# A change to a kernel

A Trainium2 kernel in raw Bass. Each change is traced through the code before it is run; then its result is given, and at the end why.

## The inputs

From the reference program:

~~~python
D_MODEL = 1024
BATCH = 1
SEQ = 256
DEPTH = 1
DEC_BATCH = 8
DEC_SEQ = 4
PAST_LEN = 2048
PAGE_SIZE = 128
D_RNN = D_MODEL
N_GATE_BLOCKS = 8
GATE_BLOCK = D_RNN // N_GATE_BLOCKS
CONV_A_WIDTH = 4
RG_C = 8.0
D_CONF = D_MODEL
CONF_WIDTH = 31
N_EXPERTS = 32
TOP_K = 4
D_EXPERT = D_MODEL
SWIGLU_LIMIT = 7.0
SWIGLU_ALPHA = 1.702
EPS = 1e-6
D_IN = D_RNN + 2 * D_CONF + 2 * D_MODEL
kernel_name = 'hawk_conformer_moe_parallel_step'
_drawn_inputs = setup_inputs
def setup_inputs(seed: int = 0) -> dict:
    key = jax.random.key(seed)
    ks = jax.random.split(key, 40)
    f32 = jnp.float32
    nrm = lambda k, shape, s: jax.random.normal(k, shape, f32) * s
    L = DEPTH
    lam_u = jax.random.uniform(ks[10], (L, D_RNN), f32, minval=0.9, maxval=0.999)
    lam_s = lam_u ** (1.0 / RG_C)
    return {
        'x_prompt': nrm(ks[0], (BATCH, SEQ, D_MODEL), 1.0),
        'x_sample': nrm(ks[1], (DEC_BATCH, DEC_SEQ, D_MODEL), 1.0),
        'state_conv_a': nrm(ks[2], (L, DEC_BATCH, CONV_A_WIDTH - 1, D_RNN), 1.0),
        'state_h': nrm(ks[3], (L, DEC_BATCH, D_RNN), 0.5),
        'state_conf': nrm(ks[4], (L, DEC_BATCH, CONF_WIDTH - 1, D_CONF), 0.5),
        'g_mix': 1.0 + nrm(ks[5], (L, D_MODEL), 0.02),
        'w_in': nrm(ks[6], (L, D_MODEL, D_IN), D_MODEL ** -0.5),
        'w_conv_a': nrm(ks[7], (L, CONV_A_WIDTH, D_RNN), CONV_A_WIDTH ** -0.5),
        'b_conv_a': nrm(ks[8], (L, D_RNN), 0.02),
        'w_rg_a': nrm(ks[9], (L, N_GATE_BLOCKS, GATE_BLOCK, GATE_BLOCK), GATE_BLOCK ** -0.5),
        'b_rg_a': nrm(ks[11], (L, D_RNN), 0.02),
        'w_rg_x': nrm(ks[12], (L, N_GATE_BLOCKS, GATE_BLOCK, GATE_BLOCK), GATE_BLOCK ** -0.5),
        'b_rg_x': nrm(ks[13], (L, D_RNN), 0.02),
        'rg_lambda': jnp.log(lam_s) - jnp.log1p(-lam_s),
        'w_conf_dw': nrm(ks[14], (L, CONF_WIDTH, D_CONF), CONF_WIDTH ** -0.5),
        'b_conf_dw': nrm(ks[15], (L, D_CONF), 0.02),
        'g_conf_ln': 1.0 + nrm(ks[16], (L, D_CONF), 0.02),
        'b_conf_ln': nrm(ks[17], (L, D_CONF), 0.02),
        'w_conf_pw': nrm(ks[18], (L, D_CONF, D_MODEL), D_CONF ** -0.5),
        'b_conf_pw': nrm(ks[19], (L, D_MODEL), 0.02),
        'w_out': nrm(ks[20], (L, D_MODEL, D_MODEL), D_MODEL ** -0.5),
        'g_ffn': 1.0 + nrm(ks[21], (L, D_MODEL), 0.02),
        'w_router': nrm(ks[22], (L, D_MODEL, N_EXPERTS), D_MODEL ** -0.5),
        'b_router': nrm(ks[23], (L, N_EXPERTS), 0.01),
        'w_gate': nrm(ks[24], (L, N_EXPERTS, D_MODEL, D_EXPERT), D_MODEL ** -0.5),
        'b_gate': nrm(ks[25], (L, N_EXPERTS, D_EXPERT), 0.02),
        'w_up': nrm(ks[26], (L, N_EXPERTS, D_MODEL, D_EXPERT), D_MODEL ** -0.5),
        'b_up': nrm(ks[27], (L, N_EXPERTS, D_EXPERT), 0.02),
        'w_down': nrm(ks[28], (L, N_EXPERTS, D_EXPERT, D_MODEL), D_EXPERT ** -0.5),
        'b_down': nrm(ks[29], (L, N_EXPERTS, D_MODEL), 0.02),
        'g_final': 1.0 + nrm(ks[30], (D_MODEL,), 0.02),
    }
def setup_inputs(seed=0):
    import zlib
    import numpy as np
    out = dict(_drawn_inputs(seed))
    spreads = {}
    factors = {'b_rg_a': 12.833,
     'b_conf_ln': 3.131,
     'b_router': 3.109,
     'b_gate': 6.605,
     'b_up': 8.0,
     'b_down': 6.285,
     'g_final': 21.28,
     'b_rg_x': 5.056}
    for name, (base, spread) in spreads.items():
        noise = np.random.default_rng([zlib.crc32(name.encode()), seed]).standard_normal(out[name].shape)
        drawn = base * np.exp(spread * noise) if base else spread * noise
        out[name] = __import__('jax').numpy.asarray(drawn.astype(out[name].dtype))
    for name, factor in factors.items():
        out[name] = (out[name] * factor).astype(out[name].dtype)
    return out
~~~

## The kernel

This version passes the check below. Parts that the changes do not touch are left out, as marked.

~~~python
from contextlib import ExitStack
import numpy as np
import concourse.bass as bass
from concourse import mybir
from concourse.alu_op_type import AluOpType as ALU
ACT = mybir.ActivationFunctionType
F32 = mybir.dt.float32
BF16 = mybir.dt.bfloat16
I32 = mybir.dt.int32
AX_X = mybir.AxisListType.X
P = 128
D = 1024
NT = D // P
T_P = 256
SEQS, STEPS = 8, 4
T_S = SEQS * STEPS
T = T_P + T_S
TILES = 3
T_PAD = TILES * P
KA, KC = 4, 31
HA, HC = KA - 1, KC - 1
E = 32
CAP = 64
# ... lines 24 to 26 left out
W_DW, W_CA, B_CA, B_RA, B_RX, LAM, B_DW, G_LN, B_LN, B_PW = 0, 31, 35, 36, 37, 38, 39, 40, 41, 42
# ... lines 28 to 34 left out
BK_GU, BK_D, BK_X, BK_SEL, BK_HT, BK_OUT = 0, 2, 3, 4, 5, 6
BANKS = 7
# ... lines 37 to 65 left out
def build(nc, A, O):
    with ExitStack() as ctx:
        def sb(name, shape, dt=F32):
            return ctx.enter_context(nc.sbuf_tensor(name, shape, dt))
        def sem(name):
            return ctx.enter_context(nc.semaphore(name))
        ring = sb("ring", [P, SLOTS, SLOT])
        acc = sb("acc", [P, TILES, D])
# ... lines 74 to 79 left out
        ident = sb("ident", [P, P])
        ones = sb("ones", [P, P])
        slot_no = sb("slot_no", [P, CAP])
        bias_rows = sb("bias_rows", [P, E], BF16)
        bias = sb("bias", [P, 3, D], BF16)
# ... lines 85 to 87 left out
        ones_h = sb("ones_h", [P, P], BF16)
        h0 = sb("h0", [P, NT, SEQS])
        stat = sb("stat", [P, 8 * TILES])
# ... lines 91 to 96 left out
        rank = sb("rank", [P, TILES, E])
# ... lines 98 to 101 left out
        ws = sb("ws", [P, WS])
        at = [0]
        def take(words):
            at[0] += words
            assert at[0] <= WS, at
            return ws[:, at[0] - words:at[0]]
# ... lines 108 to 130 left out
        mt = by_tile(ig_w)
# ... lines 132 to 146 left out
        at[0] = 0
        h_tok = take(SLOT)[:, 0:TILES * D].rearrange("p (i d) -> p i d", i=TILES)
        h_cm_w = take(NT * T_PAD)
        h_cm = h_cm_w.rearrange("p (k t) -> p k t", k=NT)
        spare = ws[:, 0:SLOT]
        g_fin = ws[:, SLOT:SLOT + D]
        w_rg_w = w_rg[:].rearrange("p m c n -> p (m c n)")
        h_split = take(3 * 2 * D // 2).bitcast(BF16).rearrange("p (s i d) -> p s i d", s=3, i=2)
        h_rows = take(D // 2).bitcast(BF16)
        x_e = take(2 * NT * CAP).rearrange("p (k b s) -> p k b s", b=2, k=NT)
        hid_t_w = take(2 * NT * CAP)
        hid_t = hid_t_w.rearrange("p (b k q s) -> p b k q s", b=2, k=KQ, q=2)
        st_h = hid_t_w[:, 0:D]
        h_rest = hid_t_w[:, 0:D]
        y_e = take(D)
        first_gu = ws[:, at[0]:at[0] + SLOT]
        g_e = take(512)
        sig_e = take(512)
        u_e = take(512)
# ... lines 166 to 173 stand in the diff
        early_down += [spare[:, k * D:(k + 1) * D] for k in range(4)]
        ps = ctx.enter_context(nc.psum_tensor("ps", [P, 8, 512], F32))
        def bank(j):
            return ps[:, j % BANKS, :]
        conv_ps = ps[:, BANKS, :].rearrange("p (n t) -> p n t", n=2)
        inv_ps = ps[:, BANKS, 0:T]
# ... lines 180 to 184 left out
        s_gain = sem("g_mix_loaded")
# ... lines 186 to 189 left out
        s_zrow = sem("spare_rows_cleared")
# ... lines 191 to 196 left out
        filled = sem("psum_filled")
# ... lines 198 to 204 left out
        s_sq = sem("squares_summed")
# ... lines 206 to 228 left out
        s_sil = sem("silu_gate_ready")
        s_s = sem("silu_ready")
        s_m = sem("merged_ready")
        s_rep = sem("sample_rows_repeated")
        s_hn = sem("h_factor_ready")
        s_split = sem("h_parts_cast")
# ... lines 235 to 240 stand in the diff
        s_cnt = sem("counts_ready")
        s_sel = sem("selections_ready")
        s_selw = sem("weighted_selections_ready")
        s_pick = sem("gate_up_bias_picks_ready")
        s_pickd = sem("down_bias_picks_ready")
        s_xg = sem("piece_inputs_gathered")
        s_xe = sem("piece_inputs_in_sbuf")
# ... lines 248 to 280 left out
        def cols(t):
            return slice(t // KQ * 512 + t % KQ, (t // KQ + 1) * 512, KQ)
# ... lines 283 to 314 left out
        def more_pieces(eng, most, piece, before=None, after=None):
# ... lines 316 to 328 left out
        with nc.Block() as block:
            @block.sync
            def _(sp):
                for i in range(2):
                    sp.dma_start(acc[:, i, :], A["x_prompt"][0, i * P:(i + 1) * P, :]).then_inc(s_x[i], 16)
                for n in range(MIX_CHUNKS):
# ... lines 335 to 339 left out
                    if n == 4:
# ... lines 341 to 344 left out
                        sp.dma_start(b_rt[:], A["b_router"].to_broadcast([P, E])).then_inc(s_rt, 16)
                        sp.dma_start(g_ffn[:].rearrange("p (q k) -> p q k", q=2),
                                     A["g_ffn"][0].rearrange("(q p k) -> p q k", q=2, k=KQ)).then_inc(s_rt, 16)
                    if n >= SLOTS:
                        sp.wait_ge(filled, JOB[LAST_FILL[n - SLOTS]] + 1)
                    for h in range(2):
# ... lines 351 to 358 left out
                        else:
                            dst = slot_half(n, h).rearrange("p (k n) -> p k n", k=4)
                            cols = slice((n - 12) * 512, (n - 11) * 512)
                            sp.dma_start(dst, w_out[:, 4 * h:4 * h + 4, cols]).then_inc(landed[n % SLOTS], 16)
                def load(e, m, slot, kind, q):
                    if type(m) is int and m < SLOTS:
                        sp.wait_ge(filled, JOB[LAST_FILL[MIX_CHUNKS - SLOTS + m]] + 1)
# ... lines 366 to 373 left out
                def load_early(k):
                    sp.dma_start(early_down[k], w_down[EARLY, k // KQ, :, k % KQ * D:(k % KQ + 1) * D]).then_inc(s_early, 16)
# ... lines 376 to 381 left out
                sp.wait_ge(filled, JOB["i7"] + 1)
# ... lines 383 to 387 left out
                sp.wait_ge(filled, JOB["gb7"] + 1)
# ... lines 389 to 394 left out
                sp.wait_ge(filled, JOB["ho1"] + 1)
# ... lines 396 to 399 left out
                sp.wait_ge(filled, JOB["out11"] + 1)
                load_gu(1, 2)
                sp.wait_ge(filled, JOB["logits1"] + 1)
# ... lines 403 to 435 left out
            def _(pool):
                pool.memset(ident[:], 0.0).then_inc(s_seed, 1)
                pool.memset(tri[:], 1.0).then_inc(s_seed, 1)
                pool.memset(ones[:], 1.0 / D).then_inc(s_const, 1)
                pool.memset(ones_h[:], 1.0).then_inc(s_const, 1)
# ... lines 441 to 449 left out
                pool.tensor_tensor(cntf[:, 0:E], ident[:, 0:E], ident[:, E:2 * E], ALU.add).then_inc(s_seed, 1)
                pool.wait_ge(s_seed, 3)
                pool.tensor_tensor(bias_rows[:], cntf[:, 0:E], ident[:, 2 * E:3 * E], ALU.add).then_inc(s_const, 1)
# ... lines 453 to 462 left out
                def split_bias(m):
                    pool.wait_ge(s_bias[m], 48)
                    for s in range(3):
# ... lines 466 to 473 left out
                        pool.tensor_tensor(raw_bias[m][0:n, :], raw_bias[m][0:n, :], bias[0:n, m, :],
                                           ALU.subtract).then_inc(s_part, 1)
                        pool.wait_ge(s_part, 4 * m + 2 * s + 2)
                for c in range(0, NT, 2):
# ... lines 478 to 484 left out
                    if c == 0:
                        pool.wait_ge(empt_v, EV("par"))
                        pool.wait_ge(empt_a, EA("stc3"))
                        pool.wait_ge(filled, JOB["sta"] + 1)
# ... lines 489 to 528 left out
                pool.wait_ge(filled, JOB["logits1"] + 1)
                pool.dma_start(g_fin, A["g_final"].rearrange("(a d) -> a d", a=1).to_broadcast([P, D])).then_inc(s_gfin, 16)
                pool.wait_ge(s_store, N_STORES)
            @block.scalar
            def _(act):
                act.dma_start(acc[0:T_S, 2, :], flat(A["x_sample"])).then_inc(s_x[2], 16)
                act.dma_start(g_mix[:], A["g_mix"][0].rearrange("(p k) -> p k", k=NT)).then_inc(s_gain, 16)
                act.wait_ge(s_const, 1)
                act.activation(stat[:, 8 * TILES - 1:], ones[:, 0:1], ACT.Sqrt)
                def empty(name):
                    act.wait_ge(filled, JOB[name] + 1)
                    return bank(JOB[name])
                def square(i, dst, sums):
                    act.activation(dst, acc[:, i, :], ACT.Square, accum_out=stat[:, sums + i:sums + i + 1]).then_inc(s_sq, 1)
# ... lines 543 to 546 left out
                for i in range(TILES):
# ... lines 548 to 550 left out
                    if i:
                        act.wait_ge(s_sq, i)
# ... lines 553 to 555 left out
                act.copy(inv_all, inv_ps).then_inc(s_inv_sb, 1)
                for c in range(NT):
# ... lines 558 to 565 left out
                    if c == 0:
                        act.wait_ge(s_lam, 1)
                        act.activation(lamw[:, 1, :], lamw[:, 0, :], ACT.Exp, scale=-1.0).then_inc(s_lexp, 1)
                    if c == 1:
# ... lines 570 to 572 left out
                        act.copy(h0[:], z[:, :, SEQS * HA:]).then_inc(empt_a, 1)
# ... lines 574 to 593 left out
                for c in range(NT):
                    act.activation(v_sq[c], vc[:, c, :], ACT.Square).then_inc(s_sqv, 1)
# ... lines 596 to 598 left out
                def silu_gates(cs):
                    for c in cs:
                        act.activation(silu[c], vc[:, c, :], ACT.Sigmoid, scale=par[:, c, G_LN:G_LN + 1],
                                       bias=par[:, c, B_LN:B_LN + 1]).then_inc(s_sil, 1)
                def recurrent_gates(cs):
                    for c in cs:
                        act.activation(rt[:, c, :], empty(f"r{c}")[:, 0:T], ACT.Sigmoid,
                                       bias=par[:, c, B_RA:B_RA + 1]).then_inc(empt_a, 1)
                        act.activation(ig[:, c, :], empty(f"i{c}")[:, 0:T], ACT.Sigmoid,
                                       bias=par[:, c, B_RX:B_RX + 1]).then_inc(empt_a, 1)
# ... lines 609 to 612 left out
                for h in range(2):
                    act.copy(st_rows[0:N_NEW, h * 512:(h + 1) * 512], empty(f"st{h}")[0:N_NEW, :]).then_inc(empt_a, 1)
# ... lines 615 to 623 left out
                for h in range(2):
                    for c in range(4 * h, 4 * h + 4):
                        act.activation(aa[:, c, :], rt[:, c, :], ACT.Exp, scale=lamw[:, 4, c:c + 1]).then_inc(ord_a, 1)
                    act.wait_ge(ord_a, 4 * h + 4)
                    for c in range(4 * h, 4 * h + 4):
                        act.activation(rt[:, c, :], rt[:, c, :], ACT.Tanh, scale=lamw[:, 5, c:c + 1]).then_inc(s_aw, 1)
# ... lines 630 to 634 left out
                for h in range(2):
                    act.copy(st_h[0:1 + SEQS, h * 512:(h + 1) * 512], empty(f"ho{h}")[0:1 + SEQS, :]).then_inc(empt_a, 1)
                def h_part(n, i, s):
                    rows = P if i < 2 else (3 - s) * T_S
                    part = h_split[:, s, i, :] if i < 2 else h_rows[0:rows, :]
                    if s == 0:
                        act.wait_ge(s_hn, n + 1)
                        ins = act.activation(part, acc[0:rows, i, :], ACT.Copy, scale=stat[0:rows, 21 + i:22 + i])
                    else:
                        act.wait_ge(s_rest, n + 1)
                        ins = act.copy(part, h_rest[0:rows, :])
                    ins.then_inc(s_split, 1)
                for n, i in enumerate((2, 0)):
                    if i == 2:
                        act.wait_ge(s_rep, 1)
                    else:
                        act.wait_ge(empt_v, EV("out01"))
                    square(i, y_e, 12)
# ... lines 653 to 669 stand in the diff
                def sigmoid(k):
                    act.wait_ge(s_gc, k + 1)
                    if not (type(k) is int and k == 0):
                        act.wait_ge(s_hid, k)
                    act.activation(sig_e, g_e, ACT.Sigmoid, scale=ALPHA).then_inc(s_sig, 1)
                def selection(g):
                    act.wait_ge(s_stp, g + 1)
                    act.copy(sel_t, ps[:, BK_SEL, 0:T_PAD]).then_inc(s_sts, 1)
                def output(k, d, last_chunk, bk=BK_D):
# ... lines 679 to 682 left out
                    for h in range(2):
                        ins = act.copy(y_e[d * CAP:(d + 1) * CAP, h * 512:(h + 1) * 512], ps[h * CAP:(h + 1) * CAP, bk, :])
# ... lines 685 to 722 left out
                def last_square(i, c):
# ... lines 724 to 727 left out
                    at = (12, 0)[c] + i
                    ins = act.activation(h_tok[:, i, c * 512:(c + 1) * 512], acc[:, i, c * 512:(c + 1) * 512], ACT.Square,
                                         accum_out=stat[:, at:at + 1])
                    if c == 1:
                        ins.then_inc(s_sq, 1)
                def last_root(i):
                    act.wait_ge(s_ms, 2 * TILES + i + 1)
                    act.activation(stat[:, 6 + i:7 + i], stat[:, 3 + i:4 + i], ACT.Sqrt, scale=1.0 / D).then_inc(s_root, 1)
# ... lines 736 to 751 left out
            def _(pe):
                def fill(name):
                    j = JOB[name]
                    if j >= BANKS:
                        if emptied_before(j - BANKS, "a"):
                            pe.wait_ge(empt_a, emptied_before(j - BANKS, "a"))
                        if emptied_before(j - BANKS, "v"):
                            pe.wait_ge(empt_v, emptied_before(j - BANKS, "v"))
                    return bank(j)
# ... lines 761 to 764 left out
                def turn_x(k, i):
                    n = min(P, T - i * P)
                    ins = turn(bank(JOB[f"hn{k}"])[:, i * P:i * P + n], acc[0:n, i, k::NT])
                    if i == TILES - 1:
                        ins.then_inc(filled, 1)
# ... lines 770 to 782 left out
                def w_in_job(name, n, h, i):
# ... lines 784 to 790 left out
                    ins.then_inc(filled, 1)
                def turn_params():
# ... lines 793 to 796 left out
                    ins.then_inc(filled, 1)
                def turn_states():
# ... lines 799 to 802 left out
                    ins.then_inc(filled, 1)
                    pe.wait_ge(s_stc, 16)
                    rows = SEQS * HC // 2
                    for i in range(4):
# ... lines 807 to 811 left out
                        ins.then_inc(filled, 1)
# ... lines 813 to 833 left out
                nc.tensor.matmul(fill("mean")[:, 0:T], ones[:], v_sum, start=True, stop=True).then_inc(filled, 1)
# ... lines 835 to 837 left out
                nc.tensor.matmul(z[:, 0:T], ones[:], v_sq[0], start=True, stop=True).then_inc(filled, 1)
                def turn_new_states():
                    pe.wait_ge(s_new, 4)
                    for h in range(2):
# ... lines 842 to 844 left out
                        ins.then_inc(filled, 1)
                pe.wait_ge(s_wrg, 32)
                for c in range(NT):
# ... lines 848 to 851 left out
                    for m, name in enumerate(("r", "i")):
                        z = fill(f"{name}{c}")
                        nc.tensor.matmul(z[:, 0:T], w_rg[:, m, c, :], xc[:, c, :], start=True, stop=True).then_inc(filled, 1)
# ... lines 855 to 859 left out
                for c in range(NT):
# ... lines 861 to 864 left out
                    ins.then_inc(filled, 1)
                pe.wait_ge(s_hs, 1)
                for h in range(2):
                    z = fill(f"ho{h}")
                    for c in range(4):
                        ins = turn(z[0:1 + SEQS, c * P:(c + 1) * P], xc[:, 4 * h + c, T_P - 1::STEPS])
                    ins.then_inc(filled, 1)
                for n in (12, 13):
                    pe.wait_ge(landed[n % SLOTS], mix_landed(n))
                def w_out_cols(k, h):
                    return slot_half(12 + h, k // 4).rearrange("p (k n) -> p k n", k=4)[:, k % 4]
                pe.wait_ge(s_m, NT)
                def out_rows(i, halves=(0, 1)):
                    for h in halves:
                        z = fill(f"out{i}{h}")
                        for k in range(NT):
# ... lines 881 to 886 stand in the diff
                    for k in range(4):
                        ins = turn(z[:, k * P:(k + 1) * P], acc[:, i, cols(4 * h + k)])
                    ins.then_inc(filled, 1)
                def logits_half(i, h, z):
                    pe.wait_ge(empt_v, EV(f"ht{i}{'ab'[h]}"))
                    for k in range(4 * h, 4 * h + 4):
# ... lines 893 to 895 left out
                def logits(i):
                    z = fill(f"logits{i}")
                    for h in range(2):
                        ins = logits_half(i, h, z)
                    ins.then_inc(filled, 1)
                z = fill("out2")
                for k in range(NT):
                    for c in range(4):
                        ins = nc.tensor.matmul(z[c * T_S:(c + 1) * T_S, 0:256], mt[:, k, 2 * P:T],
                                               w_out_cols(k, c // 2)[:, c % 2 * 256:(c % 2 + 1) * 256],
                                               start=(k == 0), stop=(k == NT - 1))
# ... lines 907 to 914 stand in the diff
                out_rows(1, (0,))
                logits(0)
                fill("ht1a")
                z = fill("out11")
                for k in range(NT):
                    if k == NT // 2:
                        turn_h(1, 0, (empt_v, EV("out10")))
                    ins = nc.tensor.matmul(z[:, :], mt[:, k, P:2 * P], w_out_cols(k, 1), start=(k == 0), stop=(k == NT - 1))
                ins.then_inc(filled, 1)
                fill("ht1b")
# ... lines 925 to 932 stand in the diff
                        rows = P if j < 2 else T_S
                        m = ones_h if j < i else (tri if j < 2 else tri_s)
# ... lines 935 to 948 stand in the diff
                    for t in range(NT):
                        z = ps[:, BK_X, t * CAP:(t + 1) * CAP]
                        for s in range(3):
                            for i in range(2):
                                nc.tensor.matmul(z, h_split[:, s, i, cols(t)], sel[:, i, b, :],
                                                 start=(s == 0 and i == 0), stop=False)
                        ins = nc.tensor.matmul(z, h_rows[:, cols(t)], sel[:, 2, b, :], start=False, stop=True)
                    ins.then_inc(s_xg, 1)
                def gather_pair(e, half):
                    if half == 0:
                        pe.wait_ge(s_sel, e)
                        if type(e) is int and e == 2:
                            pe.wait_ge(s_split, 2 * TILES)
# ... lines 962 to 977 stand in the diff
                    if not (type(k) is int and k < 2):
                        pe.wait_ge((s_gc, s_uc)[m], k)
                    for h in range(2):
                        nc.tensor.matmul(ps[h * CAP:(h + 1) * CAP, bk + m, :], pick[:, b, 0, :],
                                         bias[:, m, h * 512:(h + 1) * 512], start=True, stop=False)
                def gate_up_rows(b, q, w, last=False, bk=BK_GU):
                    w = w.rearrange("p (k n) -> p k n", k=KQ)
                    for t in range(KQ):
                        for h in range(2):
                            ins = nc.tensor.matmul(ps[h * CAP:(h + 1) * CAP, bk + q // 2, :], x_e[:, KQ * (q % 2) + t, b, :],
                                                   w[:, t, h * 512:(h + 1) * 512], start=False, stop=(last and t == KQ - 1))
                    return ins
                def gate_up_chunk(b, q, slot, fill, bk=BK_GU, last=None):
                    pe.wait_ge(landed[slot], fill)
                    gate_up_rows(b, q, ring[:, slot, :], q % 2 == 1 if last is None else last, bk).then_inc(used, 1)
                def gate_up(k, b, slots, fills, spread=None, early_waits=None, paired=True):
                    gate_up_bias(k, b, 0)
                    pe.wait_ge(s_xe, k + (2 - b if paired else 1))
# ... lines 996 to 1018 left out
                def down_bias(k, b, bk=BK_D):
                    pe.wait_ge(s_hts, k + 1)
                    pe.wait_ge(s_pickd, k + 1)
                    if not (type(k) is int and k == 0):
                        if bk == BK_D:
                            pe.wait_ge(s_y, k)
                        else:
                            pe.wait_ge(s_xe, k + 1)
# ... lines 1027 to 1035 left out
                def down_chunk(b, q, slot, fill, bk=BK_D):
                    pe.wait_ge(landed[slot], fill)
                    down_rows(b, 4 * q, [ring[:, slot, t * D:(t + 1) * D] for t in range(4)], bk).then_inc(used, 1)
# ... lines 1039 to 1045 left out
                def spread_tile(k, g, i, rows=P, bk=None):
# ... lines 1047 to 1049 left out
                    if bk is None:
                        bk = BK_OUT
                        if not (type(g) is int and g == 0 and i == 0):
                            pe.wait_ge(s_add, TILES * g + i)
                    if i < 2 or rows < P:
                        for h in range(2):
                            ins = nc.tensor.matmul(ps[:, bk + h, :], sel_t[0:rows, i * P:(i + 1) * P],
                                                   y_e[0:rows, h * 512:(h + 1) * 512], start=True, stop=True)
                    else:
                        for c in range(4):
                            ins = nc.tensor.matmul(ps[c * T_S:(c + 1) * T_S, bk, 0:256], sel_t[:, 2 * P:T],
                                                   y_e[:, c * 256:(c + 1) * 256], start=True, stop=True)
                    ins.then_inc(s_sc, 1)
                def slots_from(m0, n):
                    return [slot_of(m0 + q) for q in range(n)]
                def fills_from(m0, n, e=0):
                    return [landed_by(m0 + q, e) for q in range(n)]
# ... lines 1067 to 1075 stand in the diff
                    gate_up_bias(0, 0, m)
                pe.wait_ge(s_xe, 1)
                gate_up_chunk(0, 1, slots[0], fills[0], last=False)
                pe.wait_ge(s_xe, 2)
                for q in range(2, 4):
                    gate_up_chunk(0, q, slots[q - 1], fills[q - 1], last=(q == 3))
                for m in range(2):
# ... lines 1083 to 1138 left out
                def last_bias(c):
                    for h in range(2):
                        at = c * 512 + h * 256
# ... lines 1142 to 1150 left out
                pe.wait_ge(s_xe, E)
# ... lines 1152 to 1188 left out
            def _(dve):
# ... lines 1190 to 1194 left out
                def full(name):
                    dve.wait_ge(filled, JOB[name] + 1)
                    return bank(JOB[name])
                V = nc.vector
                for r in range(T_S, P, T_S):
                    V.memset(acc[r:r + T_S, 2, :], 0.0).then_inc(s_zero, 1)
# ... lines 1201 to 1203 left out
                def mean_square(i, n, sums):
                    m = sums + 3 + i
                    dve.wait_ge(s_sq, n)
                    V.tensor_scalar(stat[:, m:m + 1], stat[:, m - 3:m - 2], 1.0 / D, EPS, ALU.mult, ALU.add).then_inc(s_ms, 1)
# ... lines 1208 to 1216 left out
                for i in range(TILES):
                    inv = inverse_root(i, i + 1, 0)
                    V.tensor_scalar(inv_diag[:, i, :], ident[:], inv, float(D), ALU.mult, ALU.mult).then_inc(s_xn, 1)
                dve.wait_ge(s_gain, 16)
# ... lines 1221 to 1291 left out
                V.tensor_tensor(vc[:, :, :], vc[:, :, :], mean, ALU.subtract).then_inc(empt_v, 1)
# ... lines 1293 to 1334 left out
                for c in range(NT):
# ... lines 1336 to 1338 left out
                    V.tensor_tensor(mt[:, c, :], mt[:, c, :], gate_a[:, c, :], ALU.add).then_inc(s_m, 1)
                dve.wait_ge(s_m, NT)
                V.memset(h_rows[3 * T_S:, :], 0.0).then_inc(s_zrow, 1)
                def complete(i, halves=(0, 1)):
# ... lines 1343 to 1349 left out
                    for h in halves:
                        a = acc[:, i, h * 512:(h + 1) * 512]
                        V.tensor_tensor(a, full(f"out{i}{h}"), a, ALU.add).then_inc(empt_v, 1)
                def repeat_samples():
                    dve.wait_ge(empt_v, EV("out2"))
                    for r in range(1, 3):
                        ins = V.tensor_copy(acc[r * T_S:(r + 1) * T_S, 2, :], acc[0:T_S, 2, :])
                    ins.then_inc(s_rep, 1)
                def h_factor(n, i):
                    dve.wait_ge(s_root, TILES + n + 2)
                    V.reciprocal(stat[:, 21 + i:22 + i], stat[:, 18 + i:19 + i]).then_inc(s_hn, 1)
                def take_turned(i, h):
                    z = full(f"ht{i}{'ab'[h]}")[:, :].rearrange("p (k t) -> p k t", k=4)
                    V.tensor_copy(h_cm[:, 4 * h:4 * h + 4, i * P:(i + 1) * P], z).then_inc(empt_v, 1)
                def h_rows_of(i, s):
                    rows = P if i < 2 else (3 - s) * T_S
                    return rows, (h_split[:, s, i, :] if i < 2 else h_rows[0:rows, :])
                def rest(n, i):
                    dve.wait_ge(s_split, 2 * n + 1)
                    rows = h_rows_of(i, 1)[0]
                    high = h_split[:, 0, i, :] if i < 2 else h_rows[0:rows, :]
                    V.scalar_tensor_tensor(h_rest[0:rows, :], acc[0:rows, i, :], stat[0:rows, 21 + i:22 + i], high, ALU.mult,
                                           ALU.subtract).then_inc(s_rest, 1)
                def low(n, i):
                    dve.wait_ge(s_split, 2 * n + 2)
                    rows, part = h_rows_of(i, 2)
                    mid = h_split[:, 1, i, :] if i < 2 else h_rows[0:rows, :]
                    V.tensor_tensor(part, h_rest[0:rows, :], mid, ALU.subtract).then_inc(s_low, 1)
                def choose(n, i):
                    dve.wait_ge(s_hn, n + 1)
                    V.scalar_tensor_tensor(lg[:, i, 0:E], full(f"logits{i}")[:, 0:E], stat[:, 21 + i:22 + i], b_rt[:], ALU.mult,
# ... lines 1381 to 1383 left out
                    link(V.memset(top[:, i, 4:8], -3.0e38))
                    link(V.match_replace(lgr[:, i, :], top[:, i, :], lg[:, i, :], 3.0e38))
                    V.tensor_scalar(mask_h[:, i, :], lgr[:, i, 0:E], 3.0e38, None, ALU.is_equal).then_inc(s_mask, 1)
                    V.tensor_scalar(stat[:, i:i + 1], top[:, i, 0:1], -1.0, None, ALU.mult).then_inc(s_neg, 1)
                dve.wait_ge(s_rt, 48)
                V.tensor_tensor(w_rt[:], w_rt[:], g_ffn[:, :].unsqueeze(2).to_broadcast([P, NT, E]), ALU.mult)
# ... lines 1390 to 1395 stand in the diff
                mean_square(2, TILES + 1, 12)
                h_factor(0, 2)
                for h in range(2):
                    take_turned(2, h)
                rest(0, 2)
                complete(0, (1,))
                choose(0, 2)
                mean_square(0, TILES + 2, 12)
                h_factor(1, 0)
# ... lines 1405 to 1430 stand in the diff
                    ins.then_inc(s_sel, 1)
                def pick_gate_up(e, b):
                    V.tensor_copy(pick[:, b, 0, :], bias_rows[:, bass.ds(e, 1)].to_broadcast([P, CAP])).then_inc(s_pick, 1)
                def select_weighted(e, d, g, ranks):
                    if d == 0 and not (type(g) is int and g == 0):
                        dve.wait_ge(s_stp, g)
                    for i in range(TILES):
                        ins = V.tensor_scalar(sel_w[:, i, d, :], slot_no[:, :], ranks[:, i, bass.ds(e, 1)],
                                              comb[:, i, bass.ds(e, 1)], ALU.is_equal, ALU.mult)
                    ins.then_inc(s_selw, 1)
                    V.tensor_copy(pick[:, d, 1, :], bias_rows[:, bass.ds(e, 1)].to_broadcast([P, CAP])).then_inc(s_pickd, 1)
                gains = g_ffn[:, :].unsqueeze(2).to_broadcast([P, NT, CAP])
                gains_pair = g_ffn[:, :].unsqueeze(2).to_broadcast([P, NT, 2 * CAP])
                def take_inputs(k, b):
                    dve.wait_ge(s_xg, k + 1)
                    z = ps[:, BK_X, :].rearrange("p (k s) -> p k s", k=NT)
                    V.tensor_tensor(x_e[:, :, b, :], z, gains, ALU.mult).then_inc(s_xe, 1)
                def take_pair(e, half):
                    dve.wait_ge(s_xg, e + (half + 1))
                    z = ps[:, BK_X, :].rearrange("p (k s) -> p k s", k=4)
                    ks = slice(4 * half, 4 * half + 4)
                    V.tensor_tensor(x_e[:, ks].rearrange("p k b s -> p k (b s)"), z, gains_pair[:, ks, :],
                                    ALU.mult).then_inc(s_xe, 1)
                def pair_ps(m, k):
                    bk = BK_OUT if type(k) is int and k == 1 else BK_GU
# ... lines 1456 to 1476 left out
                def add_tile(g, i, bk=BK_OUT, whole=False):
# ... lines 1478 to 1480 left out
                    if i < 2 or whole:
                        ins = V.tensor_tensor(acc[:, i, :], ps[:, bk:bk + 2, :].rearrange("p h n -> p (h n)"),
                                              acc[:, i, :], ALU.add)
                    else:
                        for c in range(4):
                            a = acc[0:T_S, 2, c * 256:(c + 1) * 256]
                            ins = V.tensor_tensor(a, ps[c * T_S:(c + 1) * T_S, bk, 0:256], a, ALU.add)
                    ins.then_inc(s_add, 1)
# ... lines 1489 to 1494 stand in the diff
                link(V.tensor_copy(cntf[:, 0:E], z[:, TILES * E:(TILES + 1) * E]))
                link(V.tensor_reduce(cntf[:, E:E + 1], cntf[:, 0:E], AX_X, ALU.max))
                V.tensor_copy(counts[:, :], cntf[:, :]).then_inc(s_cnt, 1)
                V.tensor_copy(rnk2[:, :, :], rank[:, :, :]).then_inc(empt_v, 1)
# ... lines 1499 to 1508 stand in the diff
                dve.wait_ge(s_exp, TILES)
                link(V.tensor_tensor(comb[:, :, :], comb[:, :, :], mask_h[:, :, :], ALU.mult))
                link(V.tensor_reduce(stat[:, 3:6], comb[:, :, :], AX_X, ALU.add))
                link(V.tensor_scalar(stat[:, 3:6], stat[:, 3:6], 1.0e-30, None, ALU.max))
                link(V.reciprocal(stat[:, 6:9], stat[:, 3:6]))
                for i in range(TILES):
                    ins = V.tensor_scalar(comb[:, i, :], comb[:, i, :], stat[:, 6 + i:7 + i], None, ALU.mult)
                link(ins)
                low(2, 1)
# ... lines 1518 to 1521 left out
                for b in range(2):
                    select(2 + b, b, rank)
                select_weighted(0, 0, 0, rank)
# ... lines 1525 to 1559 left out
                def last_add(i, c):
# ... lines 1561 to 1568 left out
                    V.tensor_tensor(a, ps[0:n, OUT_BANKS[i] + c, :], a, ALU.add).then_inc((s_adda, s_add)[c], 1)
                def last_mean(i):
                    dve.wait_ge(s_sq, 2 * TILES + i + 1)
# ... lines 1572 to 1574 left out
                V.tensor_copy(y_e[CAP:2 * CAP, 768:1024], ps[CAP:2 * CAP, BK_D, 0:256]).then_inc(s_yb, 1)
# ... lines 1576 to 1583 left out
                def next_ranks(r):
                    dve.wait_ge(s_cnt, r)
                    V.tensor_scalar(rnk2[:, :, :], rnk2[:, :, :], -float(CAP), None, ALU.add).then_inc(s_cnt, 1)
# ... lines 1587 to 1600 left out
                def norm_again():
                    dve.wait_ge(s_fin, TILES)
                    V.memset(stat[:, 12:13], 0.0).then_inc(s_sum, 1)
# ... lines 1604 to 1631 left out
~~~

## The check

Each version is built for the chip and then run in the instruction-level simulator with its race detector on. The run must end, and the outputs must be finite and agree with the reference within bounds. A version can fail by a data race, a semaphore race, a deadlock, NaN or inf, wrong values, a read of memory that it has not written, or a refusal by the build. The simulator fills memory that was never written with NaN and refuses most reads of bytes that still belong to an earlier tile.

## Change 1, to the kernel above

~~~diff
--- before.py
+++ after.py
@@ -166,8 +166,10 @@
         hid = take(512)
         take(SLOT - 4 * 512)
         sel = take(2 * TILES * CAP // 2).bitcast(BF16).rearrange("p (i b s) -> p i b s", b=2, i=TILES)
-        sel_w = take(TILES * 2 * CAP).rearrange("p (i d s) -> p i d s", i=TILES, d=2)
-        sel_inv = sel_w
+        sel_w_w = take(TILES * 2 * CAP)
+        sel_w = sel_w_w.rearrange("p (i d s) -> p i d s", i=TILES, d=2)
+        inv_b = sel_w_w[:, 0:3 * P // 2].bitcast(BF16).rearrange("p (s t) -> p s t", s=3)
+        inv_r = sel_w_w[:, 3 * P // 2:3 * P // 2 + P]
         sel_t = take(T_PAD)
         pick = take(2 * 2 * CAP // 2).bitcast(BF16).rearrange("p (b m s) -> p b m s", b=2, m=2)
         early_down = [w_rg_w[:, 0:D], w_rg_w[:, D:2 * D], ws[:, SLOT + D:SLOT + 2 * D], st_rows[:, :]]
@@ -235,6 +237,12 @@
         s_rest = sem("h_rest_ready")
         s_low = sem("h_low_parts_ready")
         s_selp = sem("first_pair_selections_ready")
+        s_raw = sem("raw_parts_cast")
+        s_rawr = sem("raw_rests_ready")
+        s_rawl = sem("raw_low_parts_ready")
+        s_invb = sem("factor_parts_spread")
+        s_fac = sem("slot_factors_ready")
+        s_gain = sem("slot_gains_ready")
         s_neg = sem("router_shift_ready")
         s_exp = sem("router_exponentials_ready")
         s_mask = sem("mask_ready")
@@ -653,17 +661,39 @@
                     root(i, TILES + n + 1, 15)
                     for s in range(2):
                         h_part(n, i, s)
+                def half(c):
+                    return slice(c * 512, (c + 1) * 512)
+                def square_half(c, at):
+                    return act.activation(y_e[:, half(c)], acc[:, 1, half(c)], ACT.Square, accum_out=stat[:, at:at + 1])
+                def raw_high(c):
+                    act.copy(h_split[:, 0, 1, half(c)], acc[:, 1, half(c)]).then_inc(s_raw, 1)
+                def raw_mid(c):
+                    act.wait_ge(s_rawr, c + 1)
+                    act.copy(h_split[:, 1, 1, half(c)], h_rest[:, half(c)]).then_inc(s_raw, 1)
                 act.wait_ge(empt_v, EV("out10"))
-                act.activation(y_e[:, 0:512], acc[:, 1, 0:512], ACT.Square, accum_out=stat[:, 9:10])
+                square_half(0, 9)
+                raw_high(0)
+                raw_mid(0)
                 act.wait_ge(empt_v, EV("out11"))
-                act.activation(y_e[:, 512:D], acc[:, 1, 512:D], ACT.Square, accum_out=stat[:, 13:14]).then_inc(s_sq, 1)
+                raw_high(1)
+                square_half(1, 13).then_inc(s_sq, 1)
                 act.wait_ge(s_ms, 2 * TILES)
                 act.activation(stat[:, 19:20], stat[:, 16:17], ACT.Sqrt, scale=1.0 / D).then_inc(s_root, 1)
-                for s in range(2):
-                    h_part(2, 1, s)
+                raw_mid(1)
+                act.wait_ge(s_hn, TILES)
+                act.activation(inv_b[:, 0, :], ones_h[:], ACT.Copy, scale=stat[:, 22:23]).then_inc(s_invb, 1)
+                act.wait_ge(s_invb, 1)
+                act.activation(inv_r, inv_b[:, 0, :], ACT.Identity, bias=stat[:, 22:23], scale=-1.0).then_inc(s_invb, 1)
+                act.wait_ge(s_invb, 2)
+                act.copy(inv_b[:, 1, :], inv_r).then_inc(s_invb, 1)
+                act.wait_ge(s_invb, 3)
+                act.activation(inv_b[:, 2, :], inv_b[:, 1, :], ACT.Identity, bias=inv_r[:, 0:1], scale=-1.0).then_inc(s_invb, 1)
                 for n, i in enumerate(TILE_ORDER):
                     act.wait_ge(s_neg, n + 1)
                     act.activation(comb[:, i, :], lg[:, i, 0:E], ACT.Exp, bias=stat[:, i:i + 1]).then_inc(s_exp, 1)
+                act.wait_ge(s_xg, 2)
+                for s in range(2):
+                    h_part(2, 1, s)
                 def turned(k, b):
                     act.wait_ge(s_htp, k + 1)
                     act.copy(hid_t[:, b], ps[:, BK_HT, :].rearrange("p (k q s) -> p k q s", k=KQ, q=2)).then_inc(s_hts, 1)
@@ -881,6 +911,9 @@
                             ins = nc.tensor.matmul(z[:, :], mt[:, k, i * P:(i + 1) * P], w_out_cols(k, h),
                                                    start=(k == 0), stop=(k == NT - 1))
                         ins.then_inc(filled, 1)
+                def keep_warm(z, n):
+                    for _ in range(n):
+                        nc.tensor.matmul(z[:, 0:P], ident[:], ident[:], start=True, stop=True)
                 def turn_h(i, h, ready):
                     pe.wait_ge(*ready)
                     z = fill(f"ht{i}{'ab'[h]}")
@@ -907,8 +940,14 @@
                 ins.then_inc(filled, 1)
                 out_rows(0, (0,))
                 for h in range(2):
-                    turn_h(2, h, (s_rep, 1))
-                out_rows(0, (1,))
+                    fill(f"ht2{'ab'[h]}")
+                z = fill("out01")
+                for k in range(NT):
+                    if k == NT // 2:
+                        for h in range(2):
+                            turn_h(2, h, (s_rep, 1))
+                    ins = nc.tensor.matmul(z[:, :], mt[:, k, 0:P], w_out_cols(k, 1), start=(k == 0), stop=(k == NT - 1))
+                ins.then_inc(filled, 1)
                 logits(2)
                 for h in range(2):
                     turn_h(0, h, (empt_v, EV(f"out0{h}")))
@@ -925,8 +964,10 @@
                 z = fill("logits1")
                 logits_half(1, 0, z)
                 turn_h(1, 1, (empt_v, EV("out11")))
+                keep_warm(fill("rank"), 2)
                 logits_half(1, 1, z).then_inc(filled, 1)
                 z = fill("rank")
+                keep_warm(z, 5)
                 pe.wait_ge(s_mask, TILES)
                 for i in range(TILES + 1):
                     for j in range(min(i + 1, TILES)):
@@ -935,14 +976,23 @@
                         ins = nc.tensor.matmul(z[:, i * E:(i + 1) * E], m[0:rows, :], mask_h[0:rows, j, :],
                                                start=(j == 0), stop=(j == min(i, TILES - 1)))
                 ins.then_inc(filled, 1)
-                def gather_first(z, ts):
-                    for n, t in enumerate(ts):
-                        for i in range(TILES):
-                            rows = P if i < 2 else T_S
-                            ins = nc.tensor.matmul(z[:, n * 2 * CAP:(n + 1) * 2 * CAP], acc[0:rows, i, cols(t)],
-                                                   sel_inv[0:rows, i].rearrange("p b s -> p (b s)"),
-                                                   start=(i == 0), stop=(i == TILES - 1))
-                    return ins
+                def slot_factors(z):
+                    for s in range(3):
+                        nc.tensor.matmul(z, inv_b[:, s, :], sel[:, 1].rearrange("p b s -> p (b s)"), start=(s == 0), stop=False)
+                    nc.tensor.matmul(z, ones_h[:], sel[:, 0].rearrange("p b s -> p (b s)"), start=False, stop=False)
+                    nc.tensor.matmul(z, ones_h[0:T_S, :], sel[0:T_S, 2].rearrange("p b s -> p (b s)"),
+                                     start=False, stop=True).then_inc(s_fac, 1)
+                def gather_half(bk, half):
+                    for n in range(4):
+                        t = 4 * half + n
+                        z = ps[:, bk, n * 2 * CAP:(n + 1) * 2 * CAP]
+                        for s in range(3):
+                            for i in range(2):
+                                nc.tensor.matmul(z, h_split[:, s, i, cols(t)], sel[:, i].rearrange("p b s -> p (b s)"),
+                                                 start=(s == 0 and i == 0), stop=False)
+                        ins = nc.tensor.matmul(z, h_rows[:, cols(t)], sel[:, 2].rearrange("p b s -> p (b s)"),
+                                               start=False, stop=True)
+                    ins.then_inc(s_xg, 1)
                 def gather(k, b):
                     pe.wait_ge(s_sel, k - 1)
                     pe.wait_ge(s_xe, k)
@@ -962,16 +1012,7 @@
                             pe.wait_ge(s_low, TILES)
                             pe.wait_ge(s_zrow, 1)
                     pe.wait_ge(s_xe, e + half)
-                    for n in range(4):
-                        t = 4 * half + n
-                        z = ps[:, BK_X, n * 2 * CAP:(n + 1) * 2 * CAP]
-                        for s in range(3):
-                            for i in range(2):
-                                nc.tensor.matmul(z, h_split[:, s, i, cols(t)], sel[:, i].rearrange("p b s -> p (b s)"),
-                                                 start=(s == 0 and i == 0), stop=False)
-                        ins = nc.tensor.matmul(z, h_rows[:, cols(t)], sel[:, 2].rearrange("p b s -> p (b s)"),
-                                               start=False, stop=True)
-                    ins.then_inc(s_xg, 1)
+                    gather_half(BK_X, half)
                 def gate_up_bias(k, b, m, bk=BK_GU):
                     if m == 0:
                         pe.wait_ge(s_pick, k + 1)
@@ -1067,9 +1108,17 @@
                 assert JOB["rank"] % BANKS not in (BK_X, BK_SEL)
                 pe.wait_ge(empt_v, EV("logits1"))
                 pe.wait_ge(s_btab, 3)
-                pe.wait_ge(s_selp, TILES)
-                for h, bk in ((1, BK_X), (0, BK_SEL)):
-                    gather_first(ps[:, bk, :], range(4 * h, 4 * h + 4)).then_inc(s_xg, 1)
+                keep_warm(ps[:, BK_X, :], 4)
+                pe.wait_ge(s_selp, 1)
+                pe.wait_ge(s_invb, 4)
+                slot_factors(inv_ps[:, 0:2 * CAP])
+                pe.wait_ge(s_split, 2 * (TILES - 1))
+                pe.wait_ge(s_low, TILES - 1)
+                pe.wait_ge(s_raw, 4)
+                pe.wait_ge(s_rawl, 2)
+                pe.wait_ge(s_zrow, 1)
+                gather_half(BK_X, 1)
+                gather_half(BK_SEL, 0)
                 pe.wait_ge(empt_v, EV("rank"))
                 slots, fills = slots_from(0, 7), fills_from(0, 7)
                 for m in range(2):
@@ -1390,6 +1439,16 @@
                 V.tensor_copy(tri_s[0:T_S, :].rearrange("p (g t) -> p g t", g=4),
                               tri[0:T_S, 0:T_S].unsqueeze(1).to_broadcast([T_S, 4, T_S]))
                 dve.wait_ge(s_store, N_STORES)
+                def half(c):
+                    return slice(c * 512, (c + 1) * 512)
+                def raw_rest(c):
+                    dve.wait_ge(s_raw, 2 * c + 1)
+                    V.tensor_tensor(h_rest[:, half(c)], acc[:, 1, half(c)], h_split[:, 0, 1, half(c)],
+                                    ALU.subtract).then_inc(s_rawr, 1)
+                def raw_low(c):
+                    dve.wait_ge(s_raw, 2 * c + 2)
+                    V.tensor_tensor(h_split[:, 2, 1, half(c)], h_rest[:, half(c)], h_split[:, 1, 1, half(c)],
+                                    ALU.subtract).then_inc(s_rawl, 1)
                 complete(2)
                 repeat_samples()
                 complete(0, (0,))
@@ -1405,26 +1464,28 @@
                 low(0, 2)
                 for h in range(2):
                     take_turned(0, h)
+                rest(1, 0)
+                low(1, 0)
                 complete(1, (0,))
                 choose(1, 0)
-                rest(1, 0)
+                raw_rest(0)
                 take_turned(1, 0)
-                low(1, 0)
+                raw_low(0)
                 complete(1, (1,))
                 take_turned(1, 1)
                 dve.wait_ge(s_sq, 2 * TILES)
                 V.tensor_scalar(stat[:, 16:17], stat[:, 13:14], stat[:, 9:10], D * EPS, ALU.add, ALU.add).then_inc(s_ms, 1)
+                raw_rest(1)
                 h_factor(2, 1)
                 choose(2, 1)
+                raw_low(1)
                 z = full("rank")
                 zr = z[:, 0:TILES * E].rearrange("p (i e) -> p i e", i=TILES)
                 dve.wait_ge(s_mask, TILES)
                 link(V.scalar_tensor_tensor(rank[:, :, :], zr, 1.0, mask_h[:, :, :], ALU.add, ALU.mult))
-                for i in range(TILES):
-                    for b in range(2):
-                        ins = V.tensor_scalar(sel_inv[:, i, b, :], slot_no[:, :], rank[:, i, b:b + 1], stat[:, 21 + i:22 + i],
-                                              ALU.is_equal, ALU.mult)
-                    ins.then_inc(s_selp, 1)
+                V.tensor_tensor(sel[:, :, :, :],
+                                slot_no[:, :].unsqueeze(1).unsqueeze(1).to_broadcast([P, TILES, 2, CAP]),
+                                rank[:, :, 0:2].unsqueeze(3).to_broadcast([P, TILES, 2, CAP]), ALU.is_equal).then_inc(s_selp, 1)
                 def select(e, b, ranks):
                     for i in range(TILES):
                         ins = V.tensor_scalar(sel[:, i, b, :], slot_no[:, :], ranks[:, i, bass.ds(e, 1)], None, ALU.is_equal)
@@ -1489,6 +1550,12 @@
                 def add_output(g, whole=False):
                     for i in range(TILES):
                         add_tile(g, i, whole=whole)
+                dve.wait_ge(s_fac, 1)
+                for h in (1, 0):
+                    ks = slice(4 * h, 4 * h + 4)
+                    V.tensor_tensor(x_e[:, ks].rearrange("p k b s -> p k (b s)"),
+                                    inv_ps[:, 0:2 * CAP].unsqueeze(1).to_broadcast([P, 4, 2 * CAP]), gains_pair[:, ks, :],
+                                    ALU.mult).then_inc(s_gain, 1)
                 for k in range(2):
                     pick_gate_up(k, k)
                 z = full("rank")
@@ -1499,10 +1566,9 @@
                 dve.wait_ge(empt_v, EV("rank"))
                 def take_first(n, h, bk):
                     dve.wait_ge(s_xg, n + 1)
-                    ks = slice(4 * h, 4 * h + 4)
-                    V.tensor_tensor(x_e[:, ks].rearrange("p k b s -> p k (b s)"),
-                                    ps[:, bk, :].rearrange("p (k s) -> p k s", k=4), gains_pair[:, ks, :],
-                                    ALU.mult).then_inc(s_xe, 1)
+                    dve.wait_ge(s_gain, n + 1)
+                    x = x_e[:, 4 * h:4 * h + 4].rearrange("p k b s -> p k (b s)")
+                    V.tensor_tensor(x, ps[:, bk, :].rearrange("p (k s) -> p k s", k=4), x, ALU.mult).then_inc(s_xe, 1)
                 take_first(0, 1, BK_X)
                 take_first(1, 0, BK_SEL)
                 rest(2, 1)
~~~

### Trace

1. The hunks in order:
 - `sel_w_w` (384 words) gains the views `inv_b` (words 0..191, bf16 [P,3,128]) and `inv_r` (192..319). `sel_inv` goes.
 - Six semaphores are added, among them `s_gain = sem("slot_gains_ready")`.
 - ACT: tile 1 is split raw in halves, `inv_b`/`inv_r` are built, and `h_part(2,1,s)` moves behind `s_xg` 2.
 - PE: `keep_warm`; tile 2 turns move inside `out01`; warm matmuls go to the rank bank and to BK_X; `slot_factors` writes bank 7; `gather_half` replaces `gather_first`.
 - DVE: `raw_rest`, `raw_low`, one broadcast `sel` write, gains into `x_e`, and an in-place `take_first`.

2. Views. 3*128/2 = 192 and 192+128 = 320 ≤ 384, so both fit and do not overlap. `first_gu` starts at `g_e` and runs SLOT words; the takes 4*512 + (SLOT-2048) end there, so `sel` and `sel_w_w` lie outside it. ACT first writes `inv_b` after `act.wait_ge(s_hn, TILES)`. DVE raises that after its wait on `s_store` and after `complete(1,(1,))`, so PE has finished reading `mt` and the stores are done.

3. Is `s_gain` taken twice? Yes: `s_gain = sem("g_mix_loaded")` stands above and the new line rebinds the Python name before any engine block is written. The g_mix DMA therefore adds 16 to the new semaphore, and `dve.wait_ge(s_gain, 16)` waits on it. DVE can add its two increments only after that wait, so 16 can be reached by the DMA alone. The values then are 17 and 18. `dve.wait_ge(s_gain, n + 1)` asks for 1 and 2, which the DMA already met: these waits guard nothing, though they cannot hang.

4. Does the lost guard leave `x_e` open? The gain multiplies write `x_e`, and `take_first` reads it on the same engine. The Trainium skill's VectorE page warns that the drain does not make a same-engine read-after-write safe, and says a semaphore or one intervening op removes the stale read. Between them stand two `pick` copies, two `link` ops, `counts`, and `V.tensor_copy(rnk2...).then_inc(empt_v, 1)` followed by `dve.wait_ge(empt_v, EV("rank"))`. VectorE's queue is strict FIFO, and the passing loops signal only their last `ins`. The wait on the later copy covers both multiplies. The order of the increments with the waits is also fixed, since DVE itself saw 16 and then issued 17 and 18. The data is ordered; the doubled name remains an oddity.

5. ACT raw split counts. `raw_high(0)` makes `s_raw` 1, `raw_mid(0)` 2, `raw_high(1)` 3, `raw_mid(1)` 4. `raw_rest(c)` waits for 1 and 3, `raw_low(c)` for 2 and 4, `raw_mid(c)` for `s_rawr` 1 and 2. Each matches its producer.

6. Can ACT and DVE block each other? ACT stops in `raw_mid(0)` until DVE has done `rest(1,0)`, `low(1,0)`, `complete(1,(0,))`, `choose(1,0)` and `raw_rest(0)`. `rest(1,0)` needs `s_split` 3 and `low(1,0)` needs 4, both from ACT's earlier n=1 trip. `choose(1,0)` needs `logits0`, which PE issues before `out11`. `raw_low(0)` needs 2, which follows `raw_rest(0)`. ACT then waits for `out11` and squares, giving `s_sq` 3+2+1 = 6; DVE sends `s_ms`, then `raw_rest(1)`. ACT takes the root, then `raw_mid(1)`. DVE `h_factor(2,1)` wants that root; `raw_low(1)` wants 4. No cycle.

7. `h_rest` reuse. `raw_rest(0)` overwrites the low half after `low(1,0)`, which waited `s_split` 4, so ACT's read for tile 0 is over. Half 1 is disjoint. `rest(2,1)` comes after `raw_low(1)` on DVE.

8. Does the earlier write of `h_split[:, s, 1]` hit `mt`, still read by `out11`? The layout is (s, i, d): tile 0 of parts 0 to 2 lies at words 0, 1024 and 2048 of the buffer, and `h_rows` at 3072. Those are already written before `out10` and `out11` in the passing kernel. Every tile 1 piece (512, 1536, 2560) lies between two of them, so a contiguous `mt` of 8*288 words or more cannot sit there without touching them too. The takes of `mt` are left out; the neighbours close it as far as printed.

9. PE `out01`. Jobs ht2a, ht2b, out01 keep their `filled` order: both turns increment at k=4, before the final matmul's increment. The three banks differ. `fill` called twice only repeats waits. `s_rep` needs only `out2`.

10. `keep_warm(fill("rank"), 2)` sits seven jobs behind `ht0b`, emptied by `take_turned(0,1)`. Its rewriting of columns 0:128 is replaced by the rank groups, each with `start`. Warm matmuls into BK_X follow `pe.wait_ge(empt_v, EV("logits1"))` and the assert keeps rank elsewhere. The order of `empt_v` increments on DVE is unchanged.

11. `sel` in one op: output [P,3,2,64] bf16, `slot_no` with strides 0,0,1, `rank[:, :, 0:2]` with strides E,1,0. Three free dims, all SBUF at partition 0. `rank` is linked first. `s_selp` now rises once and PE waits for 1.

12. `slot_factors`: waits `s_selp` 1 and `s_invb` 4. The ACT chain gives bf16(inv), inv minus that, its bf16, and the rest, each behind its own wait. The column sum gives inv for a slot taken from tile 1, 1 for tiles 0 and 2, 0 for an empty slot. Tile 2 uses only 32 rows, so its three repeats count once. Tiles 0 and 2 are stored scaled and tile 1 raw, so factor times gather is right. The group stays in bank 7, written `start` first, `stop` last.

13. Who next writes bank 7? DVE reads it in the gain ops, one PSUM input each, before `s_xe`. The uses through BK_OUT+1 come after `pe.wait_ge(s_xe, 1)`. The earlier conv and `inv_ps` contents were consumed long before the gates.

14. Gather inputs: `s_split` 4, `s_low` 2, `s_raw` 4, `s_rawl` 2, `s_zrow` 1 cover all parts. Rows 96 to 127 of `h_rows` are zero, so `sel` there only has to be finite.

15. Overwrites afterwards. ACT rewrites `h_split` tile 1 after `s_xg` 2; `low(2,1)` needs `s_split` 6; `select(2+b, ...)` follows `take_first`, which waited `s_xg` 2. `select_weighted` follows `s_fac`, so `inv_b` is free. `acc` tile 1 is next added to by DVE after `low(2,1)`. ACT reaches `s_xg` 2 having issued all the exps, which need only `s_neg`; DVE's `s_exp` wait is satisfied. `gather_pair(2,0)` still waits for `s_split` 6 and `s_low` 3.

16. Weighing. The only defect found is the doubled `s_gain`, whose waits at 1 and 2 are already satisfied. It mixes a DMA's 16 with engine increments, but every increment is ordered with every printed wait. The riskiest access, `take_first` reading `x_e`, is closed by `dve.wait_ge(empt_v, EV("rank"))`. The forecast is a pass, with the remaining risk in how the detector treats the shared semaphore.

Verdict before the run: it passes the check (chance of passing: 80 in 100).

### Result

The version failed with a data race.

~~~text
RaceCondition: Single-core race (core 0)
WRITE(ws) without proper synchronization with prior op READ(ws) which is DVE instruction #447, but this WRITE is only synchronized with DVE instructions through #446.
Prior Instruction I-5253 : DVE TensorTensor wait:S[h_parts_cast]>=2 out=[dt.bfloat16@ws_set+20480:[[43008, 32], [1, 1024]]] in=[dt.float32@ws_set+11776:[[21504, 32], [1, 1024]], dt.bfloat16@ws_set+20480:[[43008, 32], [1, 1024]]] op=AluOpType.subtract  update:S[h_low_parts_ready]++1
Current Instruction I-5259 : DVE TensorScalarPtr wait:S[h_parts_cast]>=3 out=[dt.float32@ws_set+11776:[[21504, 128], [1, 1024]]] in=[dt.float32@acc_set:[[3072, 128], [1, 1024]], dt.float32@stat_set+21:[[24, 128], [1, 1]], dt.bfloat16@ws_set+14336:[[43008, 128], [1, 1024]]] op0=AluOpType.mult reverse0=False op1=AluOpType.subtract reverse1=False apply_transpose=False is_tensor_scalar_addr=False is_scalar_tensor_tensor=True is_tensor_tensor_scan=False negate_second_output=False  update:S[h_rest_ready]++1
~~~

## Trying a fix

The message names two VectorE operations. `low(0, 2)`, DVE #447, reads `h_rest` on 32 partitions; then `rest(1, 0)` overwrites `h_rest` on 128. Its wait, `s_split` 3, leads through ACT's `h_part(1, 0, 0)` and `s_hn` 2 back to `h_factor(1, 0)`, issued before `low(0, 2)`, so only #446 is covered. The change moved `rest(1, 0)` ahead of `complete(1, (0,))` and `choose(1, 0)`, whose `link` calls likely ordered that read. A repair must order each remainder write after the previous low part's completion. A wait on `s_low` inside `rest` does so for every tile and keeps the move. `raw_rest(0)` is covered through `out10` and `s_raw`. The gain waits are likewise empty as same-engine guards: the DMA's 16 already meets 1 and 2, so they get their own name.

~~~diff
--- before.py
+++ after.py
@@ -243,5 +243,5 @@
         s_invb = sem("factor_parts_spread")
         s_fac = sem("slot_factors_ready")
-        s_gain = sem("slot_gains_ready")
+        s_gains = sem("slot_gains_ready")
         s_neg = sem("router_shift_ready")
         s_exp = sem("router_exponentials_ready")
@@ -1415,4 +1415,6 @@
                     return rows, (h_split[:, s, i, :] if i < 2 else h_rows[0:rows, :])
                 def rest(n, i):
+                    if n:
+                        dve.wait_ge(s_low, n)
                     dve.wait_ge(s_split, 2 * n + 1)
                     rows = h_rows_of(i, 1)[0]
@@ -1556,5 +1558,5 @@
                     V.tensor_tensor(x_e[:, ks].rearrange("p k b s -> p k (b s)"),
                                     inv_ps[:, 0:2 * CAP].unsqueeze(1).to_broadcast([P, 4, 2 * CAP]), gains_pair[:, ks, :],
-                                    ALU.mult).then_inc(s_gain, 1)
+                                    ALU.mult).then_inc(s_gains, 1)
                 for k in range(2):
                     pick_gate_up(k, k)
@@ -1567,5 +1569,5 @@
                 def take_first(n, h, bk):
                     dve.wait_ge(s_xg, n + 1)
-                    dve.wait_ge(s_gain, n + 1)
+                    dve.wait_ge(s_gains, n + 1)
                     x = x_e[:, 4 * h:4 * h + 4].rearrange("p k b s -> p k (b s)")
                     V.tensor_tensor(x, ps[:, bk, :].rearrange("p (k s) -> p k s", k=4), x, ALU.mult).then_inc(s_xe, 1)
~~~

`rest(1, 0)` now waits for `s_low` 1, raised by the very read in the message, and `rest(2, 1)` for 2. Both producers stand earlier on VectorE and need only earlier ACT work, so no cycle arises. The renamed semaphore counts 1 and 2 from the gain writes alone, and adds no allocation. The main remaining risk is a second race that this one hid, around the moved tile 1 parts or the left-out lines. Chance of passing: 77 in 100.

The patched version passed the check.

The run confirms that `if n: dve.wait_ge(s_low, n)` cures the reported race; the patched version was not run on a chip. It keeps the moved order. "for every tile" is too wide: `s_low` 2 says nothing of `raw_low(1)`, the last low part before `rest(2, 1)`. That pair is ordered by `s_split` 5, through ACT's wait on `s_xg` 2 and PE's wait on `s_rawl` 2. The `link` calls, whose definition is left out, are not needed to explain the earlier order: `choose(1, 0)` waits in `full(f"logits{i}")` for `logits0`, and PE fills that only after its `empt_v` wait for `take_turned(0, 1)`, which follows `low(0, 2)` on DVE.

## Why change 1 failed

The deciding rule comes from the message: program order on DVE does not count, so an overwrite must be behind a wait on something that follows the read's completion, or behind an explicit drain on DVE that follows the read. Before the change, `complete(1, (0,))` and `choose(1, 0)`, with its wait for `logits0`, stood between the two accesses. The reader's own increment is a real ordering.

On a chip, likely only the checker objects. The Trainium skill gives VectorE a strict FIFO and a pipeline flush between ops. Its measured stale case is a read after a write, removed by one intervening op; here a write follows a read, with two ops between. Chip behaviour: not run.

The trace in hindsight. Step 7 went wrong. It tested `raw_rest(0)` against ACT's read of tile 0 and `rest(2,1)` against `raw_low(1)`, closing the latter with "comes after `raw_low(1)` on DVE", which is issue order alone, though that pair is in fact ordered. It never paired the moved `rest(1, 0)` with `low(0, 2)`. Step 1 also left that move out of its list, and step 6 asked of it only whether it could block. Step 16 then named `x_e` as the riskiest access and forecast a pass.

Step 4 had looked for a completion wait for `x_e` on the same engine; step 7 did not do so for `h_rest`. Step 8 overstates: `rest(1, 0)` and `low(1, 0)` stood after `complete(1, (0,))` in the old order, so the middle and low pieces of tile 0 were not written before `out10`.

Step 3 found the doubled `s_gain` rightly. The patched version gives the gains a name of their own, so its pass does not show whether the shared semaphore alone would have failed the check.

To carry over. When a change moves a DVE write of a scratch buffer closer to that buffer's last DVE reader, trace the write's wait back to the last DVE increment it proves. Unless an earlier wait or an explicit drain on DVE, behind the reader, already covers the read, that increment must be the reader's own or a later one.
